# A change to a kernel

A Trainium2 kernel in raw Bass. Each change is traced through the code before it is run; then its result is given, and at the end why.

## The inputs

From the reference program:

~~~python
D_MODEL = 2048
BATCH = 1
SEQ = 256
DEPTH = 1
GRID_W = 64
CTX_LEN = 256
D_MIX = D_MODEL
D_ATTN = D_MIX // 2
D_RWKV = D_MIX - D_ATTN
HEAD_DIM = 64
N_HEADS_A = D_ATTN // HEAD_DIM
N_KV_HEADS = 4
GQA_GROUP = N_HEADS_A // N_KV_HEADS
WINDOW = 128
BLOCK = 128
BAND = BLOCK + 2 * WINDOW
ROPE_BASE = 10000.0
RWKV_HEAD = 64
N_HEADS_R = D_RWKV // RWKV_HEAD
D_DECAY_LORA = max(32, int(round(1.8 * D_RWKV ** 0.5 / 32)) * 32)
D_AAA_LORA = max(32, int(round(1.8 * D_RWKV ** 0.5 / 32)) * 32)
D_GATE_LORA = max(32, int(round(0.6 * D_RWKV ** 0.8 / 32)) * 32)
D_FF = -(-(8 * D_MODEL) // (3 * 256)) * 256
NORM_EPS = 1e-6
LNX_EPS = 64e-5
MASK_VALUE = -1e30
ATTN_SPLITS = (D_ATTN, N_KV_HEADS * HEAD_DIM, N_KV_HEADS * HEAD_DIM)
RWKV_SPLITS = (D_RWKV, D_RWKV, D_RWKV, D_DECAY_LORA, D_DECAY_LORA, D_AAA_LORA, D_AAA_LORA, D_GATE_LORA)
D_IN_ATTN = sum(ATTN_SPLITS)
D_IN_RWKV = sum(RWKV_SPLITS)
D_IN = D_IN_ATTN + D_IN_RWKV
F32 = jnp.float32
DEPTH_2 = 2
def setup_inputs(seed=0):
    out = dict(first_inputs(seed))
    for name, value in second_inputs(seed + 1).items():
        if name != "x":
            out[name + "_2"] = value
    return out
def setup_inputs(seed=0):
    import zlib
    import numpy as np
    out = dict(_drawn_inputs(seed))
    spreads = {}
    factors = {'attn_sink': 8.0,
     'k_a': 4.019,
     'lnx_g': 7.203,
     'lnx_b': 8.0,
     'norm_b_2': 8.0,
     'mem_norm_g_2': 8.0,
     'kv_norm_g_2': 8.0,
     'final_norm_g_2': 2.727}
    for name, (base, spread) in spreads.items():
        noise = np.random.default_rng([zlib.crc32(name.encode()), seed]).standard_normal(out[name].shape)
        drawn = base * np.exp(spread * noise) if base else spread * noise
        out[name] = jnp.asarray(drawn.astype(out[name].dtype))
    for name, factor in factors.items():
        out[name] = (out[name] * factor).astype(out[name].dtype)
    return out
~~~

## The kernel

This version passes the check below. Parts that the changes do not touch are left out, as marked.

~~~python
import itertools
from collections import Counter
from contextlib import ExitStack
import numpy as np
import concourse.bass as bass
from concourse import mybir
F32 = mybir.dt.float32
F32R = mybir.dt.float32r
ALU = mybir.AluOpType
ACT = mybir.ActivationFunctionType
AX = mybir.AxisListType
MUL, ADD, SUB, MAX = ALU.mult, ALU.add, ALU.subtract, ALU.max
T = 256
# ... lines 14 to 43 left out
BESIDE_DENSE = (2,) * 4 + (1,) * 12 + (0,) * 20
BESIDE_FFN = (1, 0)
LATE = 41
PACED = (("ffn2", 0, 0), ("ffn2", 4, 0), ("ffn1", 8, 0), ("ffn1", 12, 0))
EARLY = (4, 5, 0, 1, 2)
def weight_stream():
# ... lines 50 to 54 left out
    def add(name, nts, kgs=range(4)):
# ... lines 56 to 98 left out
TILES = weight_stream()
GATE = next(t.j for t in TILES if t.name == "w_out")
# ... lines 101 to 106 left out
def run_all(*gens):
    live = list(gens)
    while live:
        for g in list(live):
            for _ in range(g[1]):
                if next(g[0], "end") == "end":
                    live.remove(g)
                    break
# ... lines 115 to 127 left out
def rest(g):
    for _ in g:
        pass
# ... lines 131 to 136 left out
def limited(g, n):
    for _ in range(n):
        if next(g, "end") == "end":
            return
        yield
def chain(*gens):
    for g in gens:
        yield from g
# ... lines 145 to 159 left out
        self.key, self.banks, self.wide, self.n = key, banks, wide, None
# ... lines 161 to 163 left out
class Program:
    own_sem = None
    end_sem = None
    def __init__(self, mem, io, out, sems, table, e=None):
        self.A, self.io, self.out, self.sems, self.table = mem.__getitem__, io, out, sems, table
        self.e, self.live = (e, True) if e is not None else (Silent(), False)
        self.seen, self.count, self.i, self.split, self.gate, self.g = {}, Counter(), 0, 0, GATE, 0
        self.fences, self.used, self.ropes, self.turns, self.gated = 0, {}, 0, [], None
        self.ps = self.A("ps")
        self.names()
    def sig(self, name, key, by=1):
        self.count[name] += by
        if self.live:
            assert self.table[name, key] == self.count[name], (name, key)
        else:
            assert (name, key) not in self.table, (name, key)
            self.table[name, key] = self.count[name]
        return self.sems[name]
    def wait_ge(self, name, key):
        if not self.live:
            return
        v = self.table[name, key]
        if v > self.seen.get(name, 0):
            self.seen[name] = v
            self.e.wait_ge(self.sems[name], v)
# ... lines 189 to 193 left out
    def fence(self):
        self.fences += 1
        if self.end_sem:
            self.e.drain().then_inc(self.sig(self.end_sem, self.fences), 1)
        return self.fences
    def wait_fence(self, f):
        for name in ("end_mm", "end_s", "end_v", "end_g"):
            if name != self.end_sem:
                self.wait_ge(name, f)
    def bank(self, b, name, key):
        pass
    def X(self, b):
        return self.ps[:, 4 + b, :]
    def G(self, b):
        return self.ps[:, b, :]
    def pair(self, b):
        return self.ps[:, b:b + 2, :].rearrange("p b n -> p (b n)")
    def cst(self, name, n):
        o = COLS[name]
        return self.cs[:, o:o + n]
    def names(self):
        A = self.A
        self.cs = A("const")
        self.ident, self.ones, self.blk = self.cst("ident", 128), self.cst("ones", 128), self.cst("blk", 128)
# ... lines 218 to 227 left out
        wk = A("work")
# ... lines 229 to 238 left out
        self.kT, self.qT, self.rT = A("xk"), A("hb_q"), A("hb_r")
# ... lines 240 to 248 left out
        self.rwc = A("rwc")
# ... lines 250 to 268 left out
        self.wide = [A("ob")[:, i, :] for i in range(2)]
# ... lines 270 to 279 left out
    def schedule(self):
# ... lines 281 to 294 left out
        key_value = [self.gemm("w_k", n, range(4), both, "v2", lambda j, n=n: self.ev_shift2(j, self.kT, 2 * n, 8 + 2 * n)) for n in range(4)]
        key_value += [self.gemm("w_v", n, range(4), both, "v2", lambda j, n=n: self.ev_shift2(j, self.vT, 2 * n, 16 + 2 * n)) for n in range(4)]
        run_all((self.normed(1, 1, "HB"), 4), (limited(key_value[0], 4), 1))
        token_major = [(a, 256 * tb, "A", 0, ("HA", "HB")[a], tb) for a in range(2) for tb in range(2)]
# ... lines 299 to 301 left out
        run_all((chain(*key_value[:4]), 1), (limited(modulation, 24), 2))
        run_all((chain(*key_value[4:]), 1), (limited(modulation, 32), 2))
        rest(self.after(lora_and_kv[0], modulation, (2,)))
        rest(self.after(chain(*lora_and_kv[1:]), modulation, (2,)))
        self.hb_free = self.fence()
        dense = self.after(self.dense(), modulation, BESIDE_DENSE)
# ... lines 308 to 320 stand in the diff
                          lambda j, n=n: self.ev_x(j, n, 2, 3)) for n in range(8)]
        self.rwkv_out(outs)
        self.f2 = self.fence()
        self.reload_x()
        for n, g in enumerate(outs):
            if n == 5:
                self.silu(1)
            rest(g)
        self.root_of_sums(3)
        for part, (k0, k1) in enumerate(((0, 4), (4, 8), (8, 11))):
            for j in range(2 * k0, 2 * k1):
                gate = self.gemm("ffn1", j, range(4), self.halved("B", "HA"), "v", lambda g, j=j: self.glu_gate(g, j))
                value = self.gemm("ffn3", j, range(4), self.halved("B", "HA"), "v", lambda g, j=j, k0=k0: self.swiglu(g, j, 2 * (j - 2 * k0)))
                if j:
                    rest(self.after(chain(gate, value), modulation, (0,) if part else BESIDE_FFN))
# ... lines 336 to 365 left out
        before = None
# ... lines 367 to 391 left out
    def squares(self, r):
# ... lines 393 to 422 left out
        at = T * (R % 2) if R >= 10 else 0
# ... lines 424 to 440 left out
        for b, at in enumerate(job.banks):
# ... lines 442 to 444 left out
        for at, kg in enumerate(kgs):
# ... lines 446 to 467 left out
    def dense(self):
# ... lines 469 to 485 left out
    def nothing(self, *a):
# ... lines 487 to 506 left out
    def prepare(self, n):
        self.pre_lw(n, self.take())
        yield
        self.pre_ab(n, self.take())
        yield
        self.pre_decay(n, self.take())
        yield
        self.pre_kd(n)
        yield
        self.pre_kh(n)
        yield
        self.pre_v(n, self.take())
        yield
        self.pre_k(n, self.take())
        yield
        self.pre_b(n, self.take())
        yield
        if n < 4:
            self.pre_bt(n, self.take())
            yield
            self.pre_x(n, self.take())
            yield
            self.pre_ak(n, self.take())
            yield
        else:
            for half in range(2):
                self.pre_bt2(n, half, self.take())
                yield
            self.pre_x(n, self.take())
            yield
            for half in range(2):
                self.pre_ak2(n, half, self.take())
                yield
    def last_pre(self, n):
        return (n, "ak21" if n >= 4 else "ak")
# ... lines 542 to 589 left out
                yield
            if c < 8:
                self.bonus_k(c)
                yield
    def even(self, v, lv):
# ... lines 595 to 605 stand in the diff
        in_order(FIRST_ORDER, p=preps[1], i=self.invert(0))
        for n in range(7):
            in_order(ORDER[n], a=self.advance(n), p=preps[n + 2], i=self.invert(n + 1))
        self.last_step(bonus)
    def split_attention(self):
        for c in (0, 4):
            self.split_mix(("att", c), "HB", 8 + c, 4, c)
            yield
    def last_step(self, bonus):
        self.first_pair = 4
        self.gate = GATE + 1
        self.split_ahead()
        adv = self.advance(7)
        rest(limited(adv, 2))
        rest(limited(bonus, 3))
        rest(limited(adv, 1))
        self.gate = GATE + 2
        self.split_ahead()
        rest(bonus)
        rest(adv)
    def rwkv_out(self, outs):
        self.gate = len(TILES)
        finished = chain(alternate(*[self.out_mean(p) for p in range(4)]), *[self.out_rest(c) for c in range(8)])
        run_all((finished, 4), (chain(*[limited(g, 2) for g in outs[:4]]), 1))
    bonus_begin = bonus_a = bonus_k = bonus_v = nothing
    def key_norms(self):
        yield from range(10)
    def key_scales(self):
# ... lines 634 to 640 stand in the diff
    def tile(self, name, nt, kind, acts, finish):
        m = self.m2
        self.m2 += 1
        return m, self.then_rotate(self.gemm(name, nt, range(4), self.halved(kind, acts), "v2" if finish[:3] == "rot" else "v",
                                             lambda j: self.finish(finish, j, m)))
    def then_rotate(self, g):
        for i, _ in enumerate(g):
# ... lines 648 to 679 left out
        for tiles, after in groups:
# ... lines 681 to 690 left out
        before = None
        for tiles, after in groups:
# ... lines 693 to 780 left out
class Tensor(Program):
# ... lines 782 to 785 left out
    def bank(self, b, name, key):
        if b in self.leaves:
            self.wait_ge(*self.leaves[b])
        self.leaves[b] = (name, key)
    def squares(self, r):
# ... lines 791 to 885 left out
    def attn(self):
        def scores(j):
# ... lines 888 to 890 left out
            self.wait_ge("rope_v", (2 + c, "add"))
            self.wait_ge("rope_v", (c // 4, "add"))
# ... lines 893 to 895 left out
            m.then_inc(self.sig("at_mm", (j, "s")), 1)
        def transposes(j, half):
            p = self.pbuf[j % 2][:, half, :]
            self.bank(6, "at_s", (j, half, "pt"))
            self.wait_ge("at_v", (j, half, "p"))
            for k in range(4):
                m = self.e.transpose(self.X(2)[:, 128 * k:128 * k + 128], p[:, 128 * k:128 * k + 128], self.ident)
            m.then_inc(self.sig("at_mm", (j, half, "t")), 1)
        def products(j):
# ... lines 905 to 915 left out
            m.then_inc(self.sig("at_mm", (j, "o")), 1)
# ... lines 917 to 930 left out
    def key_norms(self):
        squares = self.A("sq2")
        self.bank(2, "kk_v", "max")
        o = self.G(2)[:, 0:64].rearrange("p (b c h) -> p b c h", b=4, c=8)
        yield
        for c in range(8):
            self.wait_ge("kk_s", ("sq", c))
            for b in range(4):
                m = self.e.matmul(o[:, b, c, :], squares[:, c % 2, 128 * b:128 * b + 128], self.blk[:, ::64], start=True, stop=True)
            m.then_inc(self.sig("kk_mm", c), 1)
            yield
        yield
# ... lines 943 to 952 stand in the diff
        aup = self.A("aup")
        self.bank(k, "out_s", (c, "th"))
        self.bank(k + 1, "out_s", (c, "th"))
        for d, h in enumerate(HALF):
            m = self.e.matmul(self.ps[:, k + d, 0:256], aup[h, 128 * c:128 * c + 128], self.wdad[h, 1, 256:512],
                              start=True, stop=True, skip_group_check=True)
        m.then_inc(self.sig("out_mm", (c, "a")), 1)
    def bonus_v(self, c, k):
        gup, gup2 = self.A("gup"), self.A("gup2")
        self.bank(k, "out_v", (c, "gated"))
        self.bank(k + 1, "out_v", (c, "bonus"))
# ... lines 964 to 967 left out
        self.e.matmul(o, gup2[96:128, 128 * c:128 * c + 128], self.gd[96:128, 1, :], start=False, stop=True).then_inc(self.sig("out_mm", (c, "gate")), 1)
# ... lines 969 to 974 left out
    def pre_lw(self, n, k):
        wup, wd = self.A("wup"), self.A("lora")[:, 0, 64 * n:64 * n + 64]
        self.wait_ge("kk_s", "lora")
        self.wait_ge("ld_rwkv", 3)
# ... lines 979 to 982 left out
        m.then_inc(self.sig("pre_mm", (n, "lw")), 1)
    def pre_ab(self, n, k):
        aup, ad = self.A("aup"), self.own_blocks(n // 4)[:, 128 * (n % 4):128 * (n % 4) + 128]
        self.two_banks(k, "pre_v", (n, "ab1"))
        self.by_blocks(k, aup, ad, (n, "ab"))
    def by_blocks(self, k, lhs, rhs, key):
# ... lines 989 to 991 left out
        m.then_inc(self.sig("pre_mm", key), 1)
    def pre_decay(self, n, k):
        self.two_banks(k, "pre_s", (n, "PP"))
        self.wait_ge("pre_s", (n, "lw"))
# ... lines 996 to 1002 left out
    def turned(self, k, src, key):
# ... lines 1004 to 1006 left out
        m.then_inc(self.sig("pre_mm", key), 1)
# ... lines 1008 to 1062 left out
    def inv_x(self, n, lv, s):
        q, T1, o = self.sets[n % 2], self.half_columns, self.x_bank(s).rearrange("p t (a n) -> p t a n", a=4)
# ... lines 1065 to 1071 left out
        X, o = self.A(f"X{n % 2}")[:, 512 * s:512 * s + 512], self.inv_bank(s)
# ... lines 1073 to 1098 left out
    def adv_r(self, n, k):
        q, Z, o = self.sets[n % 2], self.joint["Z"], self.r_out
# ... lines 1101 to 1114 left out
        q, R = self.sets[n % 2], self.joint["R"]
# ... lines 1116 to 1146 left out
    def adv_yz(self, n, k):
        q, Z = self.sets[n % 2], self.joint["Z"]
# ... lines 1149 to 1181 left out
    def split_mix(self, key, dst, c, n, src):
        for k in range(c, c + n):
            self.ready[dst, k] = (low_of_mix(key), key)
    def add_squares(self):
# ... lines 1186 to 1189 left out
        sq = self.work4[4 + n % 3]
# ... lines 1191 to 1270 left out
        at = lambda m: self.ring[m % len(self.ring)]
# ... lines 1272 to 1304 left out
class Scalar(Program):
    own_sem, end_sem = "own_s", "end_s"
    def act(self, out, in_, func, **kw):
        return self.e.activation(out, in_, func, **kw)
# ... lines 1309 to 1311 left out
    def squares(self, r):
# ... lines 1313 to 1324 left out
    def root(self, r):
        bank, group = (self.X(2), 3) if r < 3 else (self.X(0), 7)
# ... lines 1327 to 1393 left out
    def ev_q(self, job, n):
        self.wait_ge("mm", job.n)
# ... lines 1396 to 1398 left out
    def ev_r(self, job, n):
        self.wait_ge("mm", job.n)
# ... lines 1401 to 1405 left out
    def ev_gd(self, job):
        self.wait_ge("mm", job.n)
# ... lines 1408 to 1414 left out
    def attn(self):
        def context(j):
            self.wait_ge("at_mm", (j, "s"))
            if j >= 2:
                self.wait_ge("at_mm", (j - 2, 1, "t"))
            else:
                self.wait_fence(self.hb_free)
            self.act(self.pbuf[j % 2][:, :, 256:512], self.ps[:, 4:6, 256:512], ACT.Copy).then_inc(self.sig("at_s", (j, "c")), 1)
        def soft(j):
            c, p, k = j // 2, self.pbuf[j % 2], 8 * (j % 8)
            self.wait_ge("at_v", (j, "nm"))
# ... lines 1426 to 1429 left out
            self.wait_ge("at_v", (j, "sink"))
            self.act(es, es, ACT.Exp).then_inc(self.sig("at_s", (j, "es")), 1)
        def transposed(j, half):
            self.wait_ge("at_mm", (j, half, "t"))
            if j >= 2:
                self.wait_ge("at_mm", (j - 2, "o"))
            self.act(self.ptbuf[j % 2][:, half], self.X(2).rearrange("p (b n) -> p b n", b=4), ACT.Copy).then_inc(
                self.sig("at_s", (j, half, "pt")), 1)
        def result(j):
            c, qb = divmod(j, 2)
            if qb:
                self.wait_ge("at_mm", (j, "o"))
                self.act(self.mix[:, c, :], self.X(3)[:, 0:256], ACT.Copy).then_inc(self.sig("at_s", (c, "out")), 1)
# ... lines 1443 to 1446 left out
        for j in range(16):
# ... lines 1448 to 1452 left out
            yield
            transposed(j, 1)
            if j + 2 < 16:
                context(j + 2)
# ... lines 1457 to 1477 stand in the diff
            for x in range(2):
# ... lines 1479 to 1486 stand in the diff
            if c >= 2:
                self.wait_ge("kk_mm", c - 2)
            self.act(self.A("sq2")[:, c % 2, :], self.kT[:, c, :], ACT.Square, scale=self.cst("k_k", 8)[:, c:c + 1]).then_inc(self.sig("kk_s", ("sq", c)), 1)
            yield
        yield
        inverse = self.A("inv")
        flat = inverse.rearrange("p b c h -> p (b c h)")
        self.wait_ge("kk_v", "max")
# ... lines 1495 to 1510 stand in the diff
        self.wait_ge("pre_v", (7, "arr1"))
        self.wait_ge("inv_mm", (6, 5, 1, "T1"))
    def bonus_a(self, c, k):
        self.wait_ge("out_mm", (c, "a"))
# ... lines 1515 to 1522 left out
        self.wait_ge("out_v", (c, "rk0"))
        self.act(rk, rk, ACT.Identity, scale=self.cols[:, 16 + c:17 + c], bias=self.cols[:, 24 + c:25 + c]).then_inc(self.sig("out_s", (c, "rk1")), 1)
    def bonus_v(self, c, k):
        self.wait_ge("out_mm", (c, "gate"))
# ... lines 1527 to 1533 stand in the diff
        lw = self.A("lw")
        self.wait_ge("pre_v", (n, "lw1"))
        self.act(lw, lw, ACT.Tanh, scale=0.5).then_inc(self.sig("pre_s", (n, "lw0")), 1)
        self.wait_ge("pre_s", (n, "lw0"))
        self.act(lw, lw, ACT.Identity, scale=-0.5 * DECAY, bias=self.A("hk")[:, 16:17]).then_inc(self.sig("pre_s", (n, "lw")), 1)
# ... lines 1539 to 1542 left out
    def pre_decay(self, n, k):
        L = self.ps[:, k:k + 2, :].rearrange("p b (c x n) -> p (b c) x n", c=4, x=2)
        self.wait_ge("pre_mm", (n, "L"))
        if n:
            self.wait_ge("pre_v", (n - 1, "bh"))
        self.act(self.A("Pinv"), self.pair(k), ACT.Exp, scale=-1.0).then_inc(self.sig("pre_s", (n, "Pinv")), 1)
# ... lines 1549 to 1552 left out
        self.act(v[:, 0], self.vT[:, :, 64 * n:64 * n + 64], ACT.Copy).then_inc(self.sig("pre_s", (n, "vf")), 1)
        self.act(v[:, 1], self.vT[:, :, self.tokens(n)[1]], ACT.Copy).then_inc(self.sig("pre_s", (n, "vb")), 1)
    def pre_v(self, n, k):
        self.wait_ge("pre_mm", (n, "v"))
        self.wait_done(n)
        self.act(self.A(f"vtok{n % 2}"), self.pair(k), ACT.Copy).then_inc(self.sig("pre_s", (n, "vt")), 1)
    def pre_k(self, n, k):
        self.wait_ge("pre_mm", (n, "k"))
        self.act(self.A(f"ktok{n % 2}"), self.pair(k), ACT.Copy).then_inc(self.sig("pre_s", (n, "kt")), 1)
    def pre_x(self, n, k):
        if n >= 2:
            self.wait_ge("inv_mm", (n - 2, 5, 1, "Xt"))
        self.act(fc16(self.A(f"X{n % 2}"))[:, :, 1::2], self.rwc[:, 224:256].unsqueeze(1).to_broadcast([128, 16, 32]),
                 ACT.Copy).then_inc(self.sig("pre_s", (n, "X")), 1)
    def pre_b(self, n, k):
        self.wait_ge("pre_mm", (n, "b"))
        self.act(self.A(f"btok{n % 2}"), self.pair(k), ACT.Copy).then_inc(self.sig("pre_s", (n, "btok")), 1)
    def inv_xt(self, n, lv, s):
# ... lines 1571 to 1574 left out
        self.act(Xt.rearrange("p (b m) -> p b m", b=2), self.inv_bank(s), ACT.Copy).then_inc(self.sig("inv_s", (n, lv, s)), 1)
    def adv_r(self, n, k):
        self.wait_ge("adv_mm", (n, "R"))
        if n:
            self.wait_ge("adv_mm", (n - 1, "U"))
        self.act(self.A("R"), self.pair(k), ACT.Copy).then_inc(self.sig("adv_s", (n, "R")), 1)
    def adv_u(self, n, k):
        self.wait_ge("adv_mm", (n, "U"))
        if n:
            self.wait_ge("adv_mm", self.last_adv(n - 1))
        self.act(self.A("U"), self.pair(k), ACT.Copy).then_inc(self.sig("adv_s", (n, "U")), 1)
    def adv_y(self, n, k):
        if n < 6:
            self.wait_ge("adv_mm", (n, "Y"))
            for d, tx in enumerate(self.tokens(n, 4)):
                self.act(self.yT[:, :, tx], fc(self.ps[:, k + d, :]), ACT.Copy).then_inc(self.sig("adv_s", (n, "y" if d else "y0")), 1)
# ... lines 1591 to 1608 left out
    def split_mix(self, key, dst, c, n, src):
# ... lines 1610 to 1670 left out
        at = 8 * lay + n
# ... lines 1672 to 1675 left out
        dst = self.ring[m % len(self.ring)]
# ... lines 1677 to 1749 left out
class Vector(Program):
# ... lines 1751 to 1753 left out
    def stt(self, *a):
        return self.e.scalar_tensor_tensor(*a)
# ... lines 1756 to 1768 left out
    def squares(self, r):
# ... lines 1770 to 1831 left out
        dst = self.mod[:, 4 * nt:4 * nt + 4].rearrange("p (f t) -> p f t", t=2)[:, :, 0]
# ... lines 1833 to 1836 left out
        dst = self.mod[:, 4 * nt:4 * nt + 4].rearrange("p (f t) -> p f t", t=2)
# ... lines 1838 to 1849 left out
        for t, at in ((0, 0), (1, 16)):
# ... lines 1851 to 1869 left out
    def rope_rest(self, R, dst, sin):
# ... lines 1871 to 1875 left out
        self.tt(dst, dst, raw, ADD).then_inc(self.sig("rope_v", (R, "add")), 1)
# ... lines 1877 to 1896 left out
    def attn(self):
        negative = self.gs[:, 16:32]
        def scores(j):
            c, qb = divmod(j, 2)
            p, k = self.pbuf[j % 2], 8 * (j % 8)
            mx, nm, es = self.cols[:, k:k + 2], self.cols[:, k + 2:k + 4], self.cols[:, k + 6:k + 8]
# ... lines 1903 to 1905 left out
            self.tt(p[:, :, 0:256], self.ps[:, 4:6, 0:256], bc(self.amask[:, qb, :], 2, 256), ADD).then_inc(self.sig("at_v", (j, "mask")), 1)
            self.wait_ge("at_v", (j, "mask"))
            self.e.tensor_reduce(mx, p, AX.X, MAX).then_inc(self.sig("at_v", (j, "mx")), 1)
            self.wait_ge("at_v", (j, "mx"))
            self.stt(nm, mx, -1.0, negative[:, 2 * c:2 * c + 2], MUL, ALU.min).then_inc(self.sig("at_v", (j, "nm")), 1)
            self.wait_ge("at_v", (j, "nm"))
            self.tt(es, nm, sink, ADD).then_inc(self.sig("at_v", (j, "sink")), 1)
        def soft(j):
# ... lines 1914 to 1916 left out
            self.tt(rs, rs, es, ADD).then_inc(self.sig("at_v", (j, "rs")), 1)
            self.wait_ge("at_v", (j, "rs"))
            self.e.reciprocal(rs, rs).then_inc(self.sig("at_v", (j, "rc")), 1)
            self.wait_ge("at_v", (j, "rc"))
            for half in range(2):
                self.ts1(p[:, half, :], p[:, half, :], rs[:, half:half + 1], None, MUL).then_inc(self.sig("at_v", (j, half, "p")), 1)
        self.wait_ge("n_tmp", (1, 15))
        self.ts1(negative, self.sink, -1.0, None, MUL).then_inc(self.sig("at_v", "negative"), 1)
        self.wait_ge("at_v", "negative")
# ... lines 1926 to 1931 left out
                soft(j + 1)
            yield
            if j + 2 < 16:
                scores(j + 2)
            yield
# ... lines 1937 to 1943 stand in the diff
        kac = self.cst("k_a", 8)
        self.ts1(cols[:, 16:24], kac, 0.5, None, MUL).then_inc(self.own(), 1)
        for d in range(2):
            self.ts1(hk[:, 0:16].rearrange("p (c x) -> p x c", x=2)[:, d], kac, 0.5, None, MUL).then_inc(self.own(), 1)
        self.ts1(cols[:, 24:32], kac, -1.0, 2.0, MUL, ADD).then_inc(self.own(), 1)
        self.ts1(cols[:, 32:48], self.cst("a0", 16), 0.5, None, MUL).then_inc(self.own(), 1)
    def key_norms(self):
        inverse = self.A("inv").rearrange("p b c h -> p (b c h)")
        for c in range(9):
            yield
        self.wait_ge("kk_mm", 7)
        self.ts1(inverse, self.G(2)[:, 0:64], 1e-12, None, MAX).then_inc(self.sig("kk_v", "max"), 1)
        self.wait_ge("kk_s", "rt")
        self.e.reciprocal(inverse, inverse).then_inc(self.sig("kk_v", "rc"), 1)
        yield
# ... lines 1959 to 1965 stand in the diff
        return v.rearrange("p x c n -> p (x c) n")
    def per_feature(self, v):
        return v.rearrange("p (x c) -> p c x", x=2).unsqueeze(3).to_broadcast([128, 8, 2, 64])
    def bank16(self, k):
        return self.pair(k).rearrange("p (c n) -> p c n", c=16)
    def mask(self, at, n):
        return self.rwc[:, at:at + 64].unsqueeze(1).to_broadcast([128, n, 64])
    def wait_done(self, n):
        if n >= 2:
# ... lines 1975 to 1981 stand in the diff
        if n:
            self.wait_ge("pre_mm", (n - 1, "v"))
        self.tt(self.A("lw"), self.pair(k), self.A("w0r"), ADD).then_inc(self.sig("pre_v", (n, "lw1")), 1)
    def pre_ab(self, n, k):
        self.wait_ge("pre_mm", (n, "ab"))
        if n:
            self.wait_ge("pre_mm", self.last_pre(n - 1))
        self.tt(self.A("t").rearrange("p (c x n) -> p c x n", c=8, x=2), self.pair(k).rearrange("p (c x n) -> p c x n", c=8, x=2),
                self.per_feature(self.cst("a0", 16)), ADD).then_inc(self.sig("pre_v", (n, "ab1")), 1)
    def pre_decay(self, n, k):
        t, u, kk, tk = self.joint["t"], self.joint["u"], self.A("kk"), self.tokens(n)
        self.wait_ge("pre_s", (n, "t"))
        for d in range(2):
            self.stt(u[:, d], t[:, d], 1.0, kk[:, :, tk[d]], ADD, MUL).then_inc(self.sig("pre_v", (n, f"u{d}")), 1)
    def pre_kd(self, n):
        t, t16, tk = self.joint["t"], fc16(self.A("t")), self.tokens(n)
        self.wait_ge("pre_v", (n, "u1"))
        self.stt(t16, t16, -1.0, bcol(self.A("hk")[:, 0:16], 16, 64), ADD, MUL).then_inc(self.sig("pre_v", (n, "tb")), 1)
        self.wait_ge("pre_v", (n, "tb"))
        for d in range(2):
            self.stt(t[:, d], t[:, d], 1.0, self.kT[:, :, tk[d]], ADD, MUL).then_inc(self.sig("pre_v", (n, f"kd{d}")), 1)
    def pre_kh(self, n):
        t, u, Pinv = self.A("t"), self.A("u"), self.A("Pinv")
        self.wait_ge("pre_v", (n, "kd1"))
        self.wait_ge("pre_s", (n, "Pinv"))
        self.tt(t, t, Pinv, MUL).then_inc(self.sig("pre_v", (n, "kh")), 1)
        self.stt(u, u, -0.5, Pinv, MUL, MUL).then_inc(self.sig("pre_v", (n, "bh")), 1)
    def pre_v(self, n, k):
        ar, kk, tk = self.sets[n % 2]["ar"], self.A("kk"), self.tokens(n)
        self.wait_ge("pre_s", (n, "PP"))
        self.wait_done(n)
        for d in range(2):
            self.tt(ar[:, d], self.PP[:, d, :, 0:64], kk[:, :, tk[d]], MUL).then_inc(self.sig("pre_v", (n, f"ar{d}")), 1)
        if n >= 2:
            self.wait_ge("adv_v", (n - 2, "z"))
        self.e.tensor_copy(self.pcs[n % 2], self.x16(self.PP)[:, :, 64]).then_inc(self.sig("pre_v", (n, "pc")), 1)
# ... lines 2018 to 2024 left out
    def pre_bt(self, n, k):
        self.wait_ge("pre_mm", (n, "bt"))
        self.tt(fc16(self.A(f"BT{n % 2}")), self.bank16(k), self.mask(256, 16), MUL).then_inc(self.sig("pre_v", (n, "BT")), 1)
    def pre_x(self, n, k):
        X = fc16(self.A(f"X{n % 2}"))[:, :, ::2]
        self.wait_ge("pre_mm", (n, "x"))
# ... lines 2031 to 2033 left out
        self.tt(X, self.bank16(k)[:, :, ::2], first, MUL).then_inc(self.sig("pre_v", (n, "X1")), 1)
        self.wait_ge("pre_v", (n, "X1"))
        self.tt(X, X, unit, ADD).then_inc(self.sig("pre_v", (n, "X")), 1)
    def pre_ak(self, n, k):
        self.wait_ge("pre_mm", (n, "ak"))
        self.tt(fc16(self.A(f"AKA{n % 2}")), self.bank16(k), self.mask(256, 16), MUL).then_inc(self.sig("pre_v", (n, "AKA")), 1)
    def two_masked(self, n, half, k, own, rest, key):
# ... lines 2041 to 2043 left out
        self.wait_ge("pre_mm", (n, f"{key}{half}"))
        for name, at, x in ((own, 256, first), (rest, 320, not first)):
            mask = self.rwc[:, at:at + 64].unsqueeze(1).unsqueeze(1).to_broadcast([128, 2, 4, 64])
            last = self.tt(q[name][:, :, cs, :], o[:, int(x)], mask, MUL)
            last.then_inc(self.sig("pre_v", (n, f"{key}{half}" if name == rest else f"{key}{half}a")), 1)
# ... lines 2049 to 2052 left out
    def inv_t1(self, n, lv, s):
        mask = self.rwc[:, 32 * lv - 32:32 * lv].unsqueeze(1).unsqueeze(1).to_broadcast([128, 2, 4, 32])
        self.wait_ge("inv_mm", (n, lv, s, "T1"))
        self.tt(self.half_columns[:, s].rearrange("p (d a) n -> p d a n", d=2), self.t_bank(s).rearrange("p d (a n) -> p d a n", a=4), mask, MUL).then_inc(self.sig("inv_v", (n, lv, s, "T1")), 1)
    def inv_x(self, n, lv, s):
        X = self.A(f"X{n % 2}")[:, 512 * s:512 * s + 512].rearrange("p (a t b e n) -> p a t b e n", a=4, t=2, e=2, n=2 ** lv)[:, :, :, :, 0, :]
# ... lines 2059 to 2067 left out
    def adv_z(self, n, k):
        Z, z16, pc = self.A("Z"), fc16(self.A("Z")), bcol(self.pcs[n % 2], 16, 64)
# ... lines 2070 to 2120 left out
    def split_mix(self, key, dst, c, n, src):
# ... lines 2122 to 2183 left out
        dst = self.ring[m % len(self.ring)]
# ... lines 2185 to 2207 left out
    def softmax_rows(self, name, of, acts, p, k, scale):
        mx, nm, rs = (self.cols[:, k + i:k + i + 1] for i in range(3))
        self.e.tensor_reduce(mx, p, AX.X, MAX).then_inc(self.sig(name, (*of, "mx")), 1)
# ... lines 2211 to 2216 left out
    def mem_head(self, h, mk, mv, mq, mg, ch):
# ... lines 2218 to 2221 left out
        mx, nm, rs = (self.cols[:, k + 2 * i:k + 2 * i + 2] for i in range(3))
# ... lines 2223 to 2279 left out
class Gpsimd(Program):
# ... lines 2281 to 2298 left out
    def ev_mem(self, job, m):
        self.wait_ge("ev_v", (job.key, 0))
        self.e.dma_start(self.io["mem_keep"][m // 8, m % 8], self.spill[m % 6]).then_inc(self.sig(f"spill{m % 6}", m, 16), 16)
# ... lines 2302 to 2314 left out
    def split_mix(self, key, dst, c, n, src):
# ... lines 2316 to 2330 left out
        dst = self.ring[m % len(self.ring)]
        for c in range(2):
            self.rope_cos(R + c, ("ev_v", (job.key, c)), dst[:, c, :], self.cos2)
    def ret_head(self, h, mq, mk, mv, mg, c, last):
        o, g = self.mix[:, 2 * h:2 * h + 2, :], self.ring[mg % len(self.ring)]
        yield
        yield
        self.wait_ge("rh_v", (h, "o"))
        for s in self.tok[mg]:
            self.wait_ge(*s)
# ... lines 2341 to 2346 stand in the diff
        for q in range(4):
            self.e.dma_start(self.m32[:, 4 * q:4 * q + 4, :], io["memT"][:, 4 * q:4 * q + 4, :]).then_inc(self.sig(f"ld_mem{q}", 0, 16), 16)
        quarters = {start + 4 * q: (dst, src, name, q) for start, dst, src, name in
                    ((20, self.mix[:, 0:16, :], "ctxT", "ld_ctx"), (52, self.xt, "xT", "ld_x")) for q in range(4)}
        for t in TILES:
            if t.j in quarters:
                dst, src, name, q = quarters[t.j]
                self.e.dma_start(dst[:, 4 * q:4 * q + 4, :], io[src][:, 4 * q:4 * q + 4, :]).then_inc(self.sig(name, q, 16), 16)
            if t.j == 60:
# ... lines 2356 to 2361 stand in the diff
            if t.j >= NRAW:
                old = TILES[t.j - NRAW]
                if old.kind == "raw":
                    self.wait_ge("ada_mm" if old.name == "ada" else "ada_v", old.a)
                else:
                    self.wait_ge("hi", old.n)
                    self.wait_ge("lo_g" if old.n % 2 else "lo_v", old.n)
            src = io[t.name][t.nt, t.kg] if t.kind != "tail" else io[t.name][t.kg]
# ... lines 2370 to 2398 left out
def memory(nc, base):
    m = {}
    def at(name, off, shape, dt=F32):
        m[name] = nc.alloc_sbuf_tensor_at(name, [128, *shape], dt, offset=base + off)[:]
    K = 1024
# ... lines 2404 to 2407 left out
    x, hbh, hbl, hah, hal, mx = 56 * K, 72 * K, 88 * K, 104 * K, 120 * K, 136 * K
# ... lines 2409 to 2425 left out
    at("rwc", c, [512])
# ... lines 2427 to 2432 left out
    at("vT", c, [8, 512])
    wk = c
    m["kk"] = m["all"][:, ARR_AT:ARR_AT + 4096].rearrange("p (c n) -> p c n", c=8)
    at("ch", hah + 8 * K, [2048])
    at("hal32", hal, [4096])
# ... lines 2438 to 2444 stand in the diff
        if n:
            at(n, hal + 4 * i * K, [1024])
    for i, n in enumerate(("vtok0", "btok0")):
        at(n, hbh + 8 * K + 4 * i * K, [1024])
    for i, n in enumerate(("BT0", "Xt0", "ktok0", "AKA0")):
        at(n, hbl + 4 * i * K, [1024])
    for i, o in enumerate(AR_AT):
# ... lines 2452 to 2468 stand in the diff
    assert wk + 7680 * 4 + base <= 229344, wk + 7680 * 4 + base
    return m
def bass_program(nc, io, out):
    with ExitStack() as ctx:
# ... lines 2473 to 2477 left out
        for kind in (Sync, Tensor, Vector, Scalar, Gpsimd):
            kind(mem, io, out, sems, table).schedule()
        block = ctx.enter_context(nc.Block())
        block.sync(lambda e: Sync(mem, io, out, sems, table, e).schedule())
        block.tensor(lambda e: Tensor(mem, io, out, sems, table, e).schedule())
        block.vector(lambda e: Vector(mem, io, out, sems, table, e).schedule())
        block.scalar(lambda e: Scalar(mem, io, out, sems, table, e).schedule())
        block.gpsimd(lambda e: Gpsimd(mem, io, out, sems, table, e).schedule())
def tables():
# ... lines 2487 to 2510 left out
    inv = (f(1.0) / (f(10000.0) ** np.linspace(0.0, 1.0, 64, dtype=f))).astype(f)
# ... lines 2512 to 2537 left out
def kernel(**inputs):
# ... lines 2539 to 2551 left out
    val = dict(sel=tab["sel"], eps=np.broadcast_to(np.array([[1e-6, 64e-5]], np.float32), (128, 2)), ident=tab["ident"], ones=tab["ones"], blk=tab["blk"], rot32=tab["rot32"], rot128=tab["rot128"], c=cc,
# ... lines 2553 to 2556 left out
               k_k=columns(g["k_k"][0]), k_a=columns(g["k_a"][0]), r_k=columns(g["r_k"][0]), lnx_g=columns(g["lnx_g"][0]),
# ... lines 2558 to 2563 left out
    arrays = dict(
# ... lines 2565 to 2571 left out
        a_up=g["a_up"][0].reshape(128, 1024), w0=np.repeat(g["w0"][0], 64, axis=0), g_up=g["g_up"][0], attn_c=tab["attn_c"], ret_c=tab["ret_c"],
        decay=tab["decay"], dil_c=tab["dil_c"], rwkv_c=tab["rwkv_c"])
    nc = _bacc.Bacc("TRN2", target_bir_lowering=False, num_devices=1)
    io, feed = {}, {}
    for name, a in arrays.items():
        a = np.ascontiguousarray(a)
        feed[f"in_{name}"] = a
        io[name] = nc.dram_tensor(f"in_{name}", a.shape, mybir.dt.from_np(a.dtype), kind="ExternalInput").ap()
    io["mem_keep"] = nc.dram_tensor("mem_keep", (2, 8, 128, 512), F32, kind="Internal").ap()
    io["x_keep"] = nc.dram_tensor("x_keep", (128, 16, T), F32, kind="Internal").ap()
# ... lines 2582 to 2586 left out
~~~

## The check

Each version is built for the chip and then run in the instruction-level simulator with its race detector on. The run must end, and the outputs must be finite and agree with the reference within bounds. A version can fail by a data race, a semaphore race, a deadlock, NaN or inf, wrong values, a read of memory that it has not written, or a refusal by the build. The simulator fills memory that was never written with NaN and refuses most reads of bytes that still belong to an earlier tile.

## Change 1, to the kernel above

~~~diff
--- before.py
+++ after.py
@@ -308,13 +308,15 @@
         rest(limited(dense, 5))
         attention = self.attn()
         run_all((limited(dense, 12), 1), (limited(attention, 12), 1))
-        run_all((dense, 1), (limited(attention, 20), 1), (self.key_norms(), 1))
-        self.rwkv_lora()
+        run_all((dense, 1), (limited(attention, 20), 1), (chain(self.rwkv_lora(), self.key_norms()), 1))
+        self.rwkv_begin()
+        preps = [self.prepare(n) for n in range(8)]
         scales = self.key_scales()
-        run_all((attention, 1), (limited(scales, 6), 3))
-        self.rwkv_load()
+        rest(limited(attention, 1))
+        rest(limited(preps[0], 2))
+        rest(attention)
         rest(scales)
-        self.rwkv()
+        self.rwkv(preps)
         self.sums = None
         mixed = [(fb, off, kind, c0, "mixed", i) for fb, off, kind, c0, _, i in xonly]
         outs = [self.gemm("w_out", n, range(4), mixed if n < 4 else self.halved("B", "mixed"), "v" if n < 4 else "v2",
@@ -595,11 +597,7 @@
         return v.rearrange("... (b t n) -> ... b t n", t=2, n=2 ** lv)[..., 0, :]
     def odd(self, v, lv):
         return v.rearrange("... (b t n) -> ... b t n", t=2, n=2 ** lv)[..., 1, :]
-    def rwkv(self):
-        self.f0 = self.fence()
-        self.rwkv_begin()
-        self.fr = self.fence()
-        preps = [self.prepare(n) for n in range(8)]
+    def rwkv(self, preps):
         bonus = self.bonus()
         preps.append(chain(limited(bonus, 13), self.split_attention(), limited(bonus, 6)))
         rest(preps[0])
@@ -634,7 +632,9 @@
         yield from range(8)
     def out_mean(self, p):
         yield from range(4)
-    rwkv_lora = rwkv_load = rwkv_begin = split_mix = nothing
+    rwkv_begin = split_mix = nothing
+    def rwkv_lora(self):
+        yield from range(6)
     out_rest = no_steps
     pre_lw = pre_ab = pre_decay = pre_v = pre_kd = pre_kh = pre_k = pre_b = pre_bt = pre_x = pre_xt = pre_ak = pre_bt2 = pre_ak2 = nothing
     adv_av = adv_r = adv_u = adv_z = adv_yz = adv_y = inv_t1 = inv_x = inv_xt = nothing
@@ -943,10 +943,10 @@
     def key_scales(self):
         squares = self.A("sq")
         for c in range(8):
-            self.bank(c % 2, "kk_v", ("kk", c))
+            self.bank(4 + c % 2, "kk_v", ("kk", c))
             self.wait_ge("kk_s", ("wide", c))
             for b in range(4):
-                m = self.e.matmul(self.G(c % 2)[:, 128 * b:128 * b + 128], squares[:, c, 128 * b:128 * b + 128], self.ident, start=True, stop=True)
+                m = self.e.transpose(self.X(c % 2)[:, 128 * b:128 * b + 128], squares[:, c % 4, 128 * b:128 * b + 128], self.ident)
             m.then_inc(self.sig("kk_mm", ("in", c)), 1)
             yield
     def bonus_a(self, c, k):
@@ -1457,21 +1457,15 @@
             yield
         result(15)
         yield
-    def rwkv_load(self):
-        self.wait_ge("mod_v", LATE - 1)
-        self.e.dma_start(self.A("aup"), self.io["a_up"]).then_inc(self.sig("ld_rwkv", 0, 16), 16)
-        self.wait_ge("at_mm", (15, "o"))
-        self.wait_ge("at_v", (15, "mask"))
-        self.wait_ge("rope_v", (9, "add"))
-        for i, (dst, name) in enumerate((("rwc", "rwkv_c"), ("wup", "w_up"), ("w0r", "w0"))):
-            self.e.dma_start(self.A(dst), self.io[name]).then_inc(self.sig("ld_rwkv", i + 1, 16), 16)
     def rwkv_lora(self):
         self.wait_ge("ev_v", (("w_wa", 0, 0), 1))
         self.wait_ge("mod_v", LATE - 1)
         f, b = (self.wdad[h].rearrange("p l (o n) -> p l o n", o=2) for h in HALF)
         to_f, to_b = (self.A("lora")[h].rearrange("p l (o n) -> p l o n", o=2) for h in HALF)
         self.act(to_f[:, 0], f[:, 0], ACT.Tanh).then_inc(self.sig("kk_s", "lora0"), 1)
+        yield
         self.act(to_b[:, 0], b[:, 0, :, ::-1], ACT.Tanh).then_inc(self.sig("kk_s", "lora1"), 1)
+        yield
         self.wait_ge("kk_s", "lora1")
         for i in range(2):
             a, to = self.wdad[:, 1, 256 * i:256 * i + 256], self.own_blocks(i).rearrange("p (k x n) -> p x k n", k=4, x=2)
@@ -1479,8 +1473,10 @@
                 v = (a[:, ::-1] if x else a).rearrange("p (k n) -> p k n", k=4)
                 self.act(to[:, x], v, ACT.Copy, scale=self.blk[:, 64 * x:64 * x + 1]).then_inc(
                     self.sig("kk_s", "lora" if i and x else f"lora{2 + 2 * i + x}"), 1)
+                yield
     def rwkv_begin(self):
-        self.wait_fence(self.f0)
+        for c in range(4):
+            self.key_scale(c)
     def key_norms(self):
         self.wait_fence(self.hb_free)
         for c in range(8):
@@ -1495,16 +1491,17 @@
         self.act(flat, flat, ACT.Sqrt).then_inc(self.sig("kk_s", "rt"), 1)
         yield
     def key_scales(self):
-        inverse = self.A("inv")
-        self.wait_ge("mm", self.used["HA"])
         for c in range(8):
-            self.wait_ge("kk_v", "rc")
-            self.act(self.A("sq")[:, c, :].rearrange("p (b h n) -> p b h n", b=4, h=2),
-                     inverse[:, :, c, :].unsqueeze(3).to_broadcast([128, 4, 2, 64]), ACT.Copy).then_inc(self.sig("kk_s", ("wide", c)), 1)
-            yield
+            if c >= 4:
+                self.wait_ge("kk_mm", ("in", c - 4))
+                self.key_scale(c)
+            yield
+    def key_scale(self, c):
+        self.wait_ge("kk_v", "rc")
+        self.act(self.A("sq")[:, c % 4, :].rearrange("p (b h n) -> p b h n", b=4, h=2),
+                 self.A("inv")[:, :, c, :].unsqueeze(3).to_broadcast([128, 4, 2, 64]), ACT.Copy).then_inc(self.sig("kk_s", ("wide", c)), 1)
     def bonus_begin(self):
-        self.wait_ge("pre_mm", (7, "lw"))
-        self.wait_ge("pre_v", (7, "lw1"))
+        self.wait_ge("pre_mm", self.last_pre(7))
         self.e.dma_start(self.A("gup"), self.io["g_up"][0:128, :]).then_inc(self.sig("ld_gup", 0, 16), 16)
         self.e.dma_start(self.A("gup2")[96:128, :], self.io["g_up"][128:160, :]).then_inc(self.sig("ld_gup", 1, 16), 16)
         self.wait_ge("pre_mm", (7, "ab"))
@@ -1527,7 +1524,7 @@
         self.act(self.A(f"gate{c // 4}")[:, c % 4, :], self.ps[:, k, 0:256], ACT.Copy, scale=self.cst("lnx_g", 8)[:, c:c + 1]).then_inc(self.sig("out_s", (c, "gate")), 1)
     def wait_done(self, n):
         if n < 2:
-            self.wait_fence(self.fr)
+            self.wait_ge("at_mm", (15, "o"))
         else:
             self.wait_ge("adv_mm", self.last_adv(n - 2))
     def pre_lw(self, n, k):
@@ -1937,7 +1934,6 @@
         yield
     def rwkv_begin(self):
         cols = self.cols
-        self.wait_fence(self.f0)
         hk = self.A("hk")
         self.e.memset(self.PP[:, :, :, 0], 1.0).then_inc(self.own(), 1)
         self.e.memset(hk[:, 16:17], -0.5 * DECAY).then_inc(self.own(), 1)
@@ -1959,7 +1955,7 @@
     def key_scales(self):
         for c in range(8):
             self.wait_ge("kk_mm", ("in", c))
-            self.stt(self.A("kk")[:, c, :], self.kT[:, c, :], self.cst("k_k", 8)[:, c:c + 1], self.G(c % 2), MUL, MUL).then_inc(
+            self.stt(self.A("kk")[:, c, :], self.kT[:, c, :], self.cst("k_k", 8)[:, c:c + 1], self.X(c % 2), MUL, MUL).then_inc(
                 self.sig("kk_v", ("kk", c)), 1)
             yield
     def x16(self, v):
@@ -1975,7 +1971,6 @@
             self.wait_ge("adv_mm", self.last_adv(n - 2))
     def pre_lw(self, n, k):
         if n == 0:
-            self.wait_fence(self.fr)
             self.wait_own()
             self.wait_ge("ld_rwkv", 3)
         self.wait_ge("pre_mm", (n, "lw"))
@@ -2341,6 +2336,15 @@
         self.tt(o, o, g, MUL).then_inc(self.sig("rh_g", h), 1)
         yield
 class Sync(Program):
+    def rwkv_load(self):
+        self.wait_ge("mod_v", LATE - 1)
+        self.e.dma_start(self.A("aup"), self.io["a_up"]).then_inc(self.sig("ld_rwkv", 0, 16), 16)
+        self.wait_ge("at_v", (15, "mask"))
+        self.wait_ge("rope_v", (9, "add"))
+        self.e.dma_start(self.A("rwc"), self.io["rwkv_c"]).then_inc(self.sig("ld_rwkv", 1, 16), 16)
+        self.wait_ge("mm", TILES[GATE - 3].n)
+        for i, (dst, name) in enumerate((("wup", "w_up"), ("w0r", "w0"))):
+            self.e.dma_start(self.A(dst), self.io[name]).then_inc(self.sig("ld_rwkv", i + 2, 16), 16)
     def schedule(self):
         A, io = self.A, self.io
         self.e.dma_start(self.cs[:, 0:NCONST], io["consts"]).then_inc(self.sig("ld_const", 0, 16), 16)
@@ -2356,6 +2360,8 @@
                 self.e.dma_start(self.silu_in, io["c_rows"]).then_inc(self.sig("ld_c", 0, 16), 16)
             if t.j == KEYS + 1:
                 self.e.dma_start(self.phc[:, 0:1024], io["attn_c"]).then_inc(self.sig("ld_attn", 0, 16), 16)
+            if t.j == GATE:
+                self.rwkv_load()
             if t.j in EARLY_LOADS:
                 assert t.j % NRAW == EARLY_LOADS[t.j][0]
                 self.wait_ge(*EARLY_LOADS[t.j][1])
@@ -2438,7 +2444,7 @@
     at("hbl32", hbl, [4096])
     at("hb_r", hbh, [8, T])
     at("hb_q", hbh + 8192, [8, T])
-    for i, n in enumerate(("Xt1", "btok1", "lw", "Pinv", "X1", "BT1", "ktok1", "AKA1", None, "vtok1", "T1", "R", "U", "Z")):
+    for i, n in enumerate(("Xt1", "btok1", "lw", "Pinv", "X1", "BT1", "ktok1", "AKA1", None, "vtok1", "wup", "w0r", "U", "Z")):
         if n:
             at(n, 4 * i * K, [1024])
     for i, n in enumerate(("t", "u", None, "X0")):
@@ -2452,17 +2458,17 @@
         m[f"ar{i}"] = m["all"][:, o:o + 1024]
     at("aup", mx + 16 * K, [1024])
     at("lora", mx + 20 * K, [2, 512])
-    at("wup", wk + 16 * K, [1024])
-    at("w0r", wk + 20 * K, [1024])
+    at("T1", wk + 16 * K, [1024])
+    at("R", wk + 20 * K, [1024])
     at("PP", c - 6144, [1040])
     at("hk", c - 6144 + 4160, [17])
-    at("sq", hal, [8, 512])
+    at("sq", mx + 8 * K, [4, 512])
     at("sq2", mx + 8 * K, [2, 512])
-    at("inv", c - 6144, [4, 8, 2])
+    at("inv", c - 6144 + 4352, [4, 8, 2])
     at("gate0", mx + 20 * K, [4, T])
     at("gate1", c - 6144, [4, T])
-    at("gup", wk + 16384, [1024])
-    at("gup2", wk + 20480, [1024])
+    at("gup", hal, [1024])
+    at("gup2", hal + 4 * K, [1024])
     at("mu", hal, [2048])
     at("ob", hal + 8192, [2, 512])
     at("rs", c - 6144 + 4352, [32])
~~~

### Trace

1. Inventory, in diff order.
- schedule: `rwkv_lora` becomes a generator chained before `key_norms` beside dense. `rwkv_begin` and two steps of `preps[0]` go between attention steps. `key_scales` runs after attention.
- `rwkv(preps)`: fences `f0` and `fr` are gone.
- Base `rwkv_lora` yields 6 times.
- Tensor `key_scales`: banks 0/1 become 4/5, matmul by ident becomes transpose, and `sq` has 4 slots.
- Scalar: `rwkv_load` removed, `rwkv_lora` yields, `rwkv_begin` writes `sq` slots 0..3, gup waits for `last_pre(7)`, and `wait_done` uses `at_mm (15,"o")`.
- Vector: two fence waits removed, and `kk` reads `X(c % 2)`.
- Sync: `rwkv_load` at tile GATE.
- memory: wup/w0r swap places with T1/R; sq, inv, gup and gup2 move.

2. Step counts of the new chain. Scalar `rwkv_lora` yields after lora0, after lora1, and after each of 2×2 copies: 6. The base gives `range(6)`. `key_norms` follows with its old counts. `run_all` drives every stream to its end, so the four compute engines' programs leave at the same place.

3. Could Scalar stall on `wait_ge("mod_v", LATE - 1)` now that it sits beside dense? BESIDE_DENSE is 2×4, 1×12, then zeros, so modulation advances only in the first 16 entries. Dense has had 5 + 12 = 17 steps before this `run_all`. If `after` spends one entry per step (its body is left out), the producer is already emitted. The `w_wa` evacuation belongs to the earlier lora tiles. No cycle shows here.

4. `own_blocks` is left out, so where Scalar's lora copies land is not fully visible. `lora` itself is at mx+20K for 4 KiB, guarded by the same mod_v wait as before.

5. Vector `rwkv_begin` writes `cols[:, 16:48]` with attention unfinished. Attention uses `k = 8*(j%8)`: j=10 at 16, j=11 at 24, j=12 at 32, j=13 at 40, j=14 at 48, j=15 at 56. By then 32 attention steps are emitted, at two per j. The printed Vector loop emits `soft(j + 1)` ahead, so soft(13) is already past, and it consumes Scalar's es for 13. Columns 48..63 stay intact.

6. PP, hk, inv. PP is 1040×4 = 4160 bytes and hk ends at 4160+68 = 4228. inv starts at 4352 and ends at 4608. The early memset of PP therefore cannot hit inv, which `key_scale(4..7)` reads later. `rs` shares 4352; its use is left out, though its name is not in these phases. Of the other tenants of this area only `gate1` is printed.

7. sq is 4×2 KiB at mx+8K, ending at mx+16K where aup begins. It overlies sq2. `key_scale` waits `kk_v "rc"`; that follows the `kk_mm 7` wait, so all sq2 readers are done. Attention writes `mix` 0..7, whose 8 KiB end at mx+8K. Slot reuse: c=4 waits `("in",0)`, c=7 waits `("in",3)`. Tensor reads `c % 4` after `("wide", c)`. Closed.

8. Banks 4/5 for `key_scales`. At c=0, `self.bank(4, ...)` waits for one recorded leaf, but both Vector (mask) and Scalar (context) read banks 4 and 5. Is the other reader ordered? Tensor has issued `transposes(15, ...)`, which waits `at_v (15, half, "p")`. That p was normalised after both the mask and the context copy. At c=2 the leaf is `("kk",0)`; at c=7 it is `("kk",5)`. Vector reads one PSUM operand, `X`, with `kT` in SBUF. The fp32 transpose through ident gives the same result as `squares.T @ ident`. Closed.

9. Sync load. Is there a cycle with pre_lw, now before the end of attention? Tensor pre_lw waits `ld_rwkv 3`. Sync waits mod_v, `at_v (15,"mask")`, `rope_v 9` and `mm` of tile GATE-3. Scores(15) come two j ahead, so they are emitted by 32 steps. All tiles below GATE were already issued. The old `at_mm (15,"o")` wait, which would have closed a cycle, is gone from the load. Scalar's pre_lw waits `lw1`, which needs only Tensor's pre_lw. Attention steps are cut at 33 in every engine; Tensor's loop lines are left out.

10. Semaphore: four DMAs share `ld_rwkv`, and the printed waits use key 3, the full 64. The Trainium skill's DMA page says only the full count proves landing, and that is the value used. Only Sync increments now, so the count is single-owner.

11. wup and w0r go to bytes 40K..48K, in the area that preparation buffers share. The wait on `TILES[GATE - 3].n` must cover the former tenant; the slot layout is left out. Later occupants formerly had to outwait R in advance(7), while wup and w0r die at pre_lw(7), so those guards are no weaker. T1 and R take wk+16K: T1's first write waits `inv_mm`, and R's waits `adv_mm (0,"R")`, both after attention's last product.

12. rwc: Scalar's `pre_x` reads it with no ld wait. It has passed `pre_v (0,"lw1")`, which Vector issued after `wait_ge("ld_rwkv", 3)`. Ordered. The overwritten attention constants are guarded by mask 15 and rope 9, as printed.

13. Removed fences and WAR. `t` at hal replaces HA data: Vector's write waits `pre_mm (0,"ab")`, and Tensor issued that after all of dense; the skill's PSUM page says matmuls complete in program order. `lw` is covered the same way. vtok0 at hbh+8K overlays hb_q; `wait_done` holds it for `at_mm (15,"o")`. BT0 and AKA0 wait for their pre_mm, later than attention. ar0 waits `pre_s (0,"PP")`, which waits a pre_mm after attention.

14. gup and gup2 at hal, hal+4K overlay t and u. Both DMAs wait `last_pre(7)` = `(7,"ak21")`, after Tensor's reads of t and u for n=7. Vector's later work, `two_masked`, reads PSUM. The stream `preps[8]` holding bonus comes after `preps[7]`, so no cycle. `mu` overlays them later, at rwkv_out, after the gate matmuls.

15. Weighing: no printed line breaks. The riskiest new access is the wup/w0r load into 40K..48K while dense is finishing, likely closed by `self.wait_ge("mm", TILES[GATE - 3].n)`, though the slot layout is left out. Next is the early PP and lora writing, whose neighbours are unprinted. The forecast is a pass, with a data race the likeliest alternative.

Verdict before the run: it passes the check (chance of passing: 73 in 100).

### Result

The version failed with a data race.

~~~text
RaceCondition: Single-core race (core 0)
READ(all_49) without proper synchronization with prior op WRITE(all_49) which is DVE instruction #578, but this READ is only synchronized with DVE instructions through #577.
Prior Instruction I-32757 : DVE TensorScalarPtr wait:S[kk_mm]>=15 out=[dt.float32@all_49_set+29696:[[53200, 128], [1, 512]]] in=[dt.float32@xk_53_set+3072:[[4096, 128], [1, 512]], dt.float32@const_57_set+974:[[1028, 128], [1, 1]], dt.float32@ps_set+2048:[[4096, 128], [1, 512]]] op0=AluOpType.mult reverse0=False op1=AluOpType.mult reverse1=False apply_transpose=False is_tensor_scalar_addr=False is_scalar_tensor_tensor=True is_tensor_tensor_scan=False negate_second_output=False  update:S[kk_v]++1
Current Instruction I-32761 : DVE TensorScalarPtr wait:S[pre_s]>=3 out=[dt.float32@u_90_set:[[1024, 128], [128, 8], [1, 64]]] in=[dt.float32@t_89_set:[[1024, 128], [128, 8], [1, 64]], 1, dt.float32@all_49_set+26624:[[53200, 128], [512, 8], [1, 64]]] op0=AluOpType.add reverse0=False op1=AluOpType.mult reverse1=False apply_transpose=False is_tensor_scalar_addr=False is_scalar_tensor_tensor=True is_tensor_tensor_scan=False negate_second_output=False  update:S[pre_v]++1
~~~

## Trying a fix

The prior operation, #578, writes `kk` chunk 6: 29696 - 26624 = 3072 = 6 * 512, and `kk_mm` 15 is eight squares plus seven transposes. The current one is `u0` of Vector `pre_decay(0)`, waiting `pre_s` 3 (lw0, lw, t) and reading all eight chunks. Tensor's bank wait before transpose 7 counts `("kk", 5)`, and Vector's wait on that transpose brings it back, hence ordering through #577. Nothing brings back chunks 6 and 7. Change 1 removed Vector's wait on fence `fr`, which followed `key_scales`. Queue order alone does not order a Vector read after a Vector write. The repair can count `("kk", 7)` before the first read. One wait in `pre_decay` also covers `pre_v`, the other printed reader, whereas one in `pre_lw` would precede the writes.

~~~diff
--- before.py
+++ after.py
@@ -1986,4 +1986,5 @@
     def pre_decay(self, n, k):
         t, u, kk, tk = self.joint["t"], self.joint["u"], self.A("kk"), self.tokens(n)
+        self.wait_ge("kk_v", ("kk", 7))
         self.wait_ge("pre_s", (n, "t"))
         for d in range(2):
~~~

Vector alone raises `kk_v`, and `("kk", 7)` is its last key-scale increment, so the count covers chunks 6 and 7. Those writes precede `pre_decay(0)` in the same stream and need nothing from it, so no cycle arises. For later n the wait is already seen. No buffer or count moves. The remaining risk is another ordering that `f0` or `fr` supplied to a left-out line, which this first race may have hidden. Chance of passing: 79 in 100.

The patched version passed the check.

The pass confirms that the reported race is gone and that no other ordering lost with `f0` or `fr` fails this check; the patched version was not run on a chip. The patch cures the fault: the first reader takes all eight chunks, so the last increment is what it needs. It gives up no part of the change and no overlap of independent work. The same wait at the end of Vector's `key_scales` would also serve.

## Why change 1 failed

The deciding rule is the race detector's: program order does not make a VectorE read of the same engine's earlier write safe, as the Trainium skill's page on VectorE also says, so the reader needs a wait that covers that write or an explicit drain between them.

Before the change two fences stood between writer and reader. Vector's drain incremented `end_v`, Scalar's `rwkv_begin` waited for `f0`, and Vector then waited for `fr`, which Scalar's own drain signalled after that wait.

Harm on a chip is unclear. The page also measured that one intervening op removed the staleness, which covers chunk 6. Chunk 7 is written directly before the reader but read last in its pattern.

The trace in hindsight. Step 13, "Removed fences and WAR", went wrong. It checked the deleted fences for overwrites across engines and left out reads of Vector's own results. No step asked who waits for `kk` before `kk[:, :, tk[d]]`.

The printed code showed it. `("kk", c)` is signalled on `kk_v`, yet `pre_decay` waits only for `pre_s` `(n, "t")`. That value likely comes from Scalar's `pre_ab`, whose lines are left out and whose step `rest(limited(preps[0], 2))` now places before `rest(scales)`, so it can say nothing about the last chunks. Step 8 even noted that at c = 7 the bank's leaf is `("kk",5)`, the point where synchronisation stops, and followed it only for the PSUM bank.

Step 15's "no printed line breaks" was false: the printed read of `kk` in `pre_decay` had lost its ordering, and the forecast of a pass was wrong with it.

To carry over. When a change removes a fence or moves a producer later, list every later read of what it wrote, on the same VectorE queue too. For each read, find a wait or an explicit drain that orders it after the last write it needs; a wait can do so directly on that write's increment or through another engine that waited for it.
